# Two-layer transformer trunk with adaptive norm modulation, attention and feed-forward

A Trainium2 kernel in Tile, and a series of changes to it. Each change is traced through the code, then its result is given.

The kernel keeps the residual `x` as eight 128-row chunks in on-chip memory and passes it through two layers, each with a mixing block and a feed-forward block. `ada_col` computes 96 modulation columns on the Vector engine from streamed weights and the activated conditioning vector `c_s`; they supply the norm scales, the shifts and the residual gates. Weights and activations are split into a high and a low part, and `mm3` issues three matmuls per product into PSUM banks drawn from two pools of four. `prefetch` and `take` stream weight units through the rotating `raw`, `whi` and `wlo` tiles. The framework derives dependencies and semaphores from tile accesses, and `pin` additionally keeps chosen instructions in program order.

## The inputs

The reference program's inputs, by name, type and shape:

~~~text
x: float32 [1, 512, 1024]
c: float32 [1, 1024]
ada_w: float32 [2, 1024, 6144]
ada_b: float32 [2, 6144]
norm_mix_g: float32 [2, 1024]
norm_ffn_g: float32 [2, 1024]
ev_w_in: float32 [1, 1024, 2560]
ev_conv_w: float32 [1, 4, 512]
ev_conv_b: float32 [1, 512]
ev_wa: float32 [1, 8, 64, 64]
ev_ba: float32 [1, 512]
ev_wx: float32 [1, 8, 64, 64]
ev_bx: float32 [1, 512]
ev_lam: float32 [1, 512]
ev_qn_g: float32 [1, 64]
ev_kn_g: float32 [1, 64]
ev_w_out: float32 [1, 1024, 1024]
od_w_in: float32 [1, 1024, 1536]
od_qn_g: float32 [1, 64]
od_kn_g: float32 [1, 64]
od_sinks: float32 [1, 16]
od_w_out: float32 [1, 1024, 1024]
ffn_w_gate: float32 [2, 1024, 2816]
ffn_w_up: float32 [2, 1024, 2816]
ffn_conv_w: float32 [2, 3, 2816]
ffn_conv_b: float32 [2, 2816]
ffn_w_down: float32 [2, 2816, 1024]
~~~

## The kernel

This version passes the check below. Parts that the changes do not touch are left out, as marked.

~~~python
from contextlib import ExitStack
import numpy as np
import concourse.bass as bass
import concourse.tile as tile
from concourse import mybir
from concourse._compat import with_exitstack
F32 = mybir.dt.float32
F32R = mybir.dt.float32r
BF16 = mybir.dt.bfloat16
AF = mybir.ActivationFunctionType
ALU = mybir.AluOpType
P = 128
S = 512
D = 1024
KC = D // P
NB = S // P
DFF = 2816
NFF = DFF // P
PLAIN = (NFF, 4)
PAIRS = [tuple(range(n, NFF, 2)) for n in PLAIN]
NWS = [4 * len(p) + 3 for p in PAIRS]
DOWN_AT = ((9, 17), (10, 18))
EPS = 1e-6
NEG = -1.0e30
_COLS = {}
_n = 0
for _name, _w in (
    ("ada_b0", 48), ("nmg0", 8), ("pad", 8), ("ada_b1", 48), ("nmg1", 8), ("nfg0", 8), ("nfg1", 8),
    ("lam", 4), ("cw", 16), ("cb", 4), ("ba", 4), ("bx", 4),
    ("qg0", 1), ("kg0", 1), ("qg1", 1), ("kg1", 1),
    ("fw0", 66), ("fw1", 66), ("fb0", 22), ("fb1", 22), ("sinks", 16),
# ... lines 32 to 34 left out
NCOLS = _n
UNITS = {}
# ... lines 37 to 45 left out
NUNITS = _u
# ... lines 47 to 49 left out
ADA_STEPS = (0, 1, 2, 1, 1)
FULL = slice(0, S)
HALVES = (slice(0, S // 2), slice(S // 2, S))
@with_exitstack
def trunk(ctx, tc, xT, cvec, cols, adaw, wu, ws, w6, gate, cst, cstb, outT):
    nc = tc.nc
    V, A, PE = nc.vector, nc.scalar, nc.tensor
    const = ctx.enter_context(tc.tile_pool(name="const", bufs=1))
    wpool = ctx.enter_context(tc.tile_pool(name="wpool", bufs=4))
    work = ctx.enter_context(tc.tile_pool(name="work", bufs=2))
    pmm = ctx.enter_context(tc.tile_pool(name="pmm", bufs=4, space=bass.MemoryType.PSUM))
    paux = ctx.enter_context(tc.tile_pool(name="paux", bufs=8 - 4, space=bass.MemoryType.PSUM))
    def mm_bank(name):
        return pmm.tile([P, 512], F32, tag="mm", name=name)
    def aux_bank(name):
        return paux.tile([P, 512], F32, tag="aux", name=name)
    def bank(sel, name):
        return aux_bank(name) if sel else mm_bank(name)
    def raw_tile(name):
        return wpool.tile([P, 1024], F32, tag="raw", name=name, bufs=3)
    def pin(i):
        return tc.keep_in_program_order(i)
    c_s = const.tile([P, D], F32, name="c_s")
    col = const.tile([P, NCOLS], F32, name="col")
    x = const.tile([P, KC, S], F32, name="x")
    hpool = ctx.enter_context(tc.tile_pool(name="hpool", bufs=1))
    def h_tiles(name):
        return [hpool.tile([P, KC, S], F32R, tag=f"h{i}", name=f"{name}_{i}") for i in range(2)]
    hh, hl = h_tiles("h0")
    cs = const.tile([P, 128 + 256 + 66], F32, name="cs")
    csb = const.tile([P, 256], BF16, name="csb")
    ident = cs[:, 0:128]
    eblk = cs[:, 128:194]
    mask1 = cs[:, 194:450]
    identb = csb[:, 0:128]
    maskb = csb[:, 128:256]
    ones = const.tile([P, P], F32, name="ones")
    zero = const.tile([P, 1], F32, name="zero")
    epst = const.tile([P, 1], F32, name="epst")
    gg = const.tile([P, 2], F32, name="gg")
    s8 = const.tile([P, 8], F32, name="s8")
    nsink = const.tile([P, 16], F32, name="nsink")
    dummy = const.tile([P, 1], F32, name="dummy")
    nsh = const.tile([P, KC], F32, name="nsh")
    c_row = const.tile([1, D], F32, name="c_row")
    nc.sync.dma_start(c_row, cvec)
    V.memset(ones, 1.0 / D)
    V.memset(zero, 0.0)
    V.memset(epst, EPS)
    def head_sums(st, s, c, i=0, first=True, last=True):
        PE.matmul(st[32 * c:32 * c + 32], eblk[:, 32 - i:64 - i], s, start=first, stop=last,
                  tile_position=(0, 32 * c))
    def head_columns(dst, st, nc_, name):
        n = 32 * nc_
        msb = work.tile([P, S], F32, tag="sd", name=f"msb_{name}", bufs=1)
        V.tensor_copy(msb[:n], st[:n])
        tq = aux_bank(f"tq_{name}")
        for t in range(NB):
            PE.transpose(tq[:, t * P:t * P + n], msb[:n, t * P:(t + 1) * P], ident[:n, :n])
        tv = tq.rearrange("p (t c i) -> p t c i", t=NB, c=4)[:, :, :nc_, :dst.shape[3]]
        A.activation(dst, tv, AF.Sqrt, bias=epst)
        V.reciprocal(dst, dst)
    def head_spread(b, d, c):
        e = work.tile([P, NB, P], F32, tag="sq", name=f"e_{c}")
        ev = e.rearrange("p t (i k) -> p t i k", i=2)
        src = d[:, :, c, 0:2].unsqueeze(3).to_broadcast([P, NB, 2, 64])
        A.activation(ev, src, AF.Copy)
        for t in range(NB):
            PE.matmul(b[:, t * P:(t + 1) * P], e[:, t], ident, start=True, stop=True)
    def C(name, i=0, w=1):
        o, n = _COLS[name]
        assert i + w <= n
        return col[:, o + i:o + i + w]
    def fetch(i):
        raw = raw_tile(f"raw_{i}")
        nc.sync.dma_start(raw, wu[i])
        return raw
    def prep(i, raw=None, pin=lambda i: i, into=None):
        raw = raw or fetch(i)
        if into is None:
            into = [wpool.tile([P, 1024], F32R, tag=t, name=f"{t}_{i}") for t in ("whi", "wlo")]
        hi, lo = into
        pin(A.activation(hi, raw, AF.Copy))
        pin(V.tensor_tensor(out=lo, in0=raw, in1=hi.bitcast(F32), op=ALU.subtract))
        return hi, lo
# ... lines 135 to 137 left out
    def prep_spare(keys, tiles):
        for i, key in enumerate(keys):
            pending.remove(key)
            spare[key] = prep(key, into=[t[:, i] for t in tiles])
    def prefetch(ahead, pin=lambda i: i):
        while pending and len(ready) < ahead:
            key = pending.pop(0)
            ready[key] = prep(key, None, pin)
    def take(key, ahead=3, pin=lambda i: i):
        if key in spare:
            return spare.pop(key)
        prefetch(1, pin)
        r = ready.pop(key)
        prefetch(ahead, pin)
        return r
    def unit(name, i=0):
        return UNITS[name] + i
    def split(dst_hi, dst_lo, src, pin=lambda i: i):
        pin(A.activation(dst_hi, src, AF.Copy))
        pin(V.tensor_tensor(out=dst_lo, in0=src, in1=dst_hi.bitcast(F32), op=ALU.subtract))
    def copy(on_act, dst, src):
        if on_act:
            A.activation(dst, src, AF.Copy)
        else:
            V.tensor_copy(dst, src)
    def mm3(out, whi, wlo, rhi, rlo, first, last):
        PE.matmul(out, whi, rhi, start=first, stop=False)
        PE.matmul(out, whi, rlo, start=False, stop=False)
        return PE.matmul(out, wlo, rhi, start=False, stop=last)
    ada = const.tile([P, 2, 48], F32, name="ada")
    gs = const.tile([P, 4, KC], F32, name="gs")
    ada_q = [(l, s, m) for l in range(2) for s in (1, 0, 2, 4, 3, 5) for m in range(8)][16:]
    def ada_load(l, s, m):
        t = wpool.tile([P, 1024], F32, tag="adaw", name=f"adaw_{l}_{s}_{m}", bufs=2)
        nc.sync.dma_start(t, adaw[l, s * 8 + m])
        return t
    def ada_col(l, s, m, t):
        return V.tensor_tensor_reduce(
            out=t, in0=t, in1=c_s, scale=1.0, scalar=C(f"ada_b{l}", s * 8 + m),
            op0=ALU.mult, op1=ALU.add, accum_out=ada[:, l, s * 8 + m:s * 8 + m + 1])
    def ada_step(n=1):
        for _ in range(n):
            if ada_q:
                q = ada_q.pop(0)
                t = ada_load(*q)
                with tc.high_priority(offset=-100):
                    pin(ada_col(*q, t))
    def ada_need(l, s):
        while any(q[0] == l and q[1] == s for q in ada_q):
            ada_step()
    def ada_ap(l, s, m, w=1):
        return ada[:, l, s * 8 + m:s * 8 + m + w]
    def make_gs(l, ffn, m=0, w=KC):
        g = C(("nfg" if ffn else "nmg") + str(l), m, w)
        V.scalar_tensor_tensor(
            out=gs[:, 2 * l + ffn, m:m + w], in0=ada_ap(l, 4 if ffn else 1, m, w), scalar=1.0,
            in1=g, op0=ALU.add, op1=ALU.mult)
    class Norm:
        def __init__(self, l, ffn):
            self.l, self.ffn, self.tag = l, ffn, f"{l}_{ffn}"
            self.acc = work.tile([P, S], F32, tag="acc", name=f"acc_{self.tag}", bufs=1)
            self.r = None
            self.place = None
        def square(self, m, sl, pin=lambda i: i):
            if m == 0:
                A.activation(self.acc[:, sl], x[:, 0, sl], AF.Square)
                return
            s = work.tile([P, S], F32, tag="sq", name=f"sq_{self.tag}_{m}_{sl.start}")
            pin(A.activation(s[:, sl], x[:, m, sl], AF.Square))
            V.tensor_tensor(out=self.acc[:, sl], in0=self.acc[:, sl], in1=s[:, sl], op=ALU.add)
        def rstd(self, sl, parts=None, pin=lambda i: i, b=None):
            parts = parts or [self.acc[:, sl]]
            self.b = b or aux_bank(f"ms_{self.tag}_{sl.start}")
            n = 2 * len(parts)
            for i, a_ in enumerate(parts):
                for j in range(2):
                    k = 2 * i + j
                    pin(PE.matmul(self.b[:, j:j + 1], a_[:, j * P:(j + 1) * P], ones[:, 0:1], start=k == 0, stop=k == n - 1))
            self.d = work.tile([P, 2], F32, tag="sd2", name=f"sd_{self.tag}_{sl.start}")
            pin(A.activation(self.d, self.b[:, 0:2], AF.Sqrt, bias=epst))
            pin(V.reciprocal(self.d, self.d))
        def spread(self, pin=lambda i: i):
            for j in range(2):
                pin(PE.matmul(self.b[:, 256 + j * P:256 + (j + 1) * P], self.d[:, j:j + 1].to_broadcast([P, P]), ident,
                              start=True, stop=True))
            return self.b[:, 256:512]
        def keep(self, b, sl, pin=lambda i: i):
            if self.r is None:
                self.r = work.tile([P, S], F32, tag="rstd", name=f"rstd_{self.tag}", bufs=1)
            pin(A.activation(self.r[:, sl], b, AF.Copy))
        def chunk(self, m, sl, r=None, pin=lambda i: i, between=lambda: None, then=lambda w: None):
            l, ffn = self.l, self.ffn
            if self.place is None:
                t = work.tile([P, S], F32, tag="ht", name=f"ht_{self.tag}_{m}_{sl.start}")[:, sl]
            else:
                t = self.place(m, sl)
            pin(V.scalar_tensor_tensor(out=t, in0=x[:, m, sl], scalar=gs[:, 2 * l + ffn, m:m + 1],
                                       in1=self.r[:, sl] if r is None else r, op0=ALU.mult, op1=ALU.mult))
            w = between()
            sh = ada_ap(l, 3 if ffn else 0, m)
            pin(A.activation(hh[:, m, sl], t, AF.Identity, bias=sh))
            then(w)
            pin(V.scalar_tensor_tensor(out=hl[:, m, sl], in0=t, scalar=sh, in1=hh[:, m, sl].bitcast(F32),
                                       op0=ALU.add, op1=ALU.subtract))
            return w
        def half(self, sl, pin=lambda i: i):
            with tc.high_priority():
                b = self.spread(pin)
                for m in range(KC):
                    self.chunk(m, sl, b)
        def start(self, sl, pin=lambda i: i):
            with tc.high_priority():
                self.rstd(sl, None, pin)
    def preload(func):
        pin(A.activation(dummy, epst, func))
    def proj(bank, w, sl=FULL):
        for k in range(KC):
            ws = slice(k * P, (k + 1) * P)
            mm3(bank[:, sl], w[0][:, ws], w[1][:, ws], hh[:, k, sl], hl[:, k, sl], k == 0, k == KC - 1)
    def add_x(bank, l, s, m, sl):
        V.scalar_tensor_tensor(out=x[:, m, sl], in0=bank[:, sl], scalar=ada_ap(l, s, m), in1=x[:, m, sl],
                               op0=ALU.mult, op1=ALU.add)
    keep = ctx.enter_context(tc.tile_pool(name="keep", bufs=1))
    def kept(name, shape, dtype=F32R):
        return [keep.tile(shape, dtype, tag=f"y{i}", name=f"{name}_{i}") for i in range(2)]
    lay0 = ExitStack()
    pers = lay0.enter_context(tc.tile_pool(name="l0", bufs=1))
    q2 = [pers.tile([P, 4, S], F32R, name=f"q0_{i}") for i in range(2)]
    k2 = [pers.tile([P, 4, S], F32R, name=f"k0_{i}") for i in range(2)]
    kl = [pers.tile([P, 4, S], F32R, name=f"kl0_{i}") for i in range(2)]
    xcs = pers.tile([P, 2, 2, S], F32R, tag="v", name="xcs")
    rkq = pers.tile([P, NB, 4, 4], F32, name="rkq")
    nrq = pers.tile([P, NB, 4, 4], F32, name="nrq")
    first_w = kept("first_w", [P, 2, D], F32)
    first = {}
    def load_first(s, m):
        t = first_w[s][:, m % 2]
        nc.sync.dma_start(t, adaw[0, s * 8 + m])
        first[s, m] = t
    def first_col(s, m):
        return pin(ada_col(0, s, m, first[s, m]))
    qk_raw = {}
    def fetch_qk(m):
        load_first(1, m)
        load_first(0, m)
        qk_raw[m] = fetch(pending.pop(0))
    nc.gpsimd.dma_start(col[:, :64], cols[:, :64])
    nc.gpsimd.dma_start(cs[:, 0:128], cst[:, 0:128])
    for m in range(0, KC, 2):
        nc.sync.dma_start(x[:, m:m + 2], xT[:, m:m + 2])
    fetch_qk(0)
    fetch_qk(1)
    nrm = Norm(0, 0)
    ms = aux_bank("ms0")
    warm = aux_bank("warm")
    def busy(n):
        for _ in range(n):
            pin(PE.matmul(warm[:, :P], ones, ones, start=True, stop=True))
    busy(8)
    for i in range(2):
        cb = mm_bank(f"c{i}")
        pin(PE.matmul(cb, ones[0:1], c_row[:, i * S:(i + 1) * S], start=True, stop=True))
        pin(A.activation(c_s[:, i * S:(i + 1) * S], cb, AF.Silu, scale=float(D)))
    busy(12)
    with tc.high_priority():
        for m in range(0, KC, 2):
            s = wpool.tile([P, 2, S], F32, tag="whi", name=f"sq0_{m}")
            pin(A.activation(s, x[:, m:m + 2], AF.Square))
            pin(V.tensor_tensor(out=s[:, 0], in0=s[:, 0], in1=s[:, 1], op=ALU.add))
            for j in range(NB):
                pin(PE.matmul(ms[:, j:j + 1], s[:, 0, j * P:(j + 1) * P], ones[:, 0:1], start=m + j == 0,
                              stop=m + j == KC - 2 + NB - 1))
            busy(3)
        preload(AF.Sqrt)
        sd = work.tile([P, NB], F32, tag="sd2", name="sd0")
        pin(A.activation(sd, ms[:, 0:NB], AF.Sqrt, bias=epst))
        first_col(1, 0)
        make_gs(0, 0, 0, 1)
        pin(V.reciprocal(sd, sd))
        first_col(0, 0)
        rb = aux_bank("rb0")
        for j in range(NB):
            pin(PE.matmul(rb[:, j * P:(j + 1) * P], sd[:, j:j + 1].to_broadcast([P, P]), ident, start=True, stop=True))
        busy(4)
        def first_weights():
            raw = qk_raw.pop(0)
            whi, wlo = (wpool.tile([P, 1024], F32R, tag=n, name=f"{n}_0") for n in ("whi", "wlo"))
            pin(V.tensor_copy(whi, raw))
            return whi, wlo, raw
        whi, wlo, raw = nrm.chunk(0, FULL, rb, pin, first_weights, lambda w:
                                  pin(V.tensor_tensor(out=w[1], in0=w[2], in1=w[0].bitcast(F32), op=ALU.subtract)))
        nrm.keep(rb, FULL, pin)
    def rg_tile(name):
        return pers.tile([P, S], F32, tag="rg", name=name, bufs=8)
    banks = [bank(b >= 4, f"qk{b}") for b in range(8)]
    def qk(m, w):
        for b in range(8):
            ws = slice(b * P, (b + 1) * P)
            mm3(banks[b], w[0][:, ws], w[1][:, ws], hh[:, m], hl[:, m], False, m == KC - 1)
    for a_, b_ in ((whi, hh), (wlo, hh), (whi, hl)):
        for b in range(8):
            PE.matmul(banks[b], a_[:, b * P:(b + 1) * P], b_[:, 0], start=a_ is whi and b_ is hh, stop=False)
    fetch_qk(2)
    for m in range(1, KC):
        first_col(1, m)
        make_gs(0, 0, m, 1)
        first_col(0, m)
        w = nrm.chunk(m, FULL, None, pin, lambda: prep(unit("l0_qk", m), qk_raw.pop(m), pin))
        if m == 1:
            nc.sync.dma_start(col[:, 64:], cols[:, 64:])
            nc.sync.dma_start(cs[:, 128:], cst[:, 128:])
            nc.sync.dma_start(csb, cstb)
        if m + 2 < KC:
            fetch_qk(m + 2)
        if m == 4:
            sp = softplus_exp(nc, const, C("lam", 0, 4))
            preload(AF.Sqrt)
        qk(m, w)
    prefetch(2)
    kraw = [rg_tile(f"kraw{c}") for c in range(4)]
    qlo = keep.tile([P, 4, S], F32R, tag="y0", name="qlo")
    st, done = None, []
    for pair in ((0, 1), (4, 5), (2, 3), (6, 7)):
        s = {}
        for b in pair:
            c = b % 4
            s[b] = work.tile([P, S], F32, tag="ht" if b < 4 else "sq", name=f"sqk_{b}", bufs=2)
            A.activation(s[b], banks[b], AF.Square)
            if b < 4:
                split(q2[0][:, c], qlo[:, c], banks[b])
            else:
                copy(c % 2, kraw[c], banks[b])
        if st is None:
            st = aux_bank("st")
        for b in pair:
            first = (b + 4) % 8 not in done
            done.append(b)
            head_sums(st, s[b], b % 4, 2 if b < 4 else 0, first, not first)
    for dst, src in ((q2[1][64:128], q2[0][64:128]), (q2[1][0:64], qlo[64:128]), (q2[0][64:128], qlo[0:64])):
        nc.gpsimd.dma_start(dst, src)
# ... lines 378 to 382 left out
    for c in range(4):
        b = aux_bank(f"rk{c}")
        head_spread(b, rkq, c)
        kn = work.tile([P, S], F32, tag="ht", name=f"kn_{c}")
# ... lines 387 to 394 left out
    for pair in ((0, 1), (2, 3)):
        r, ig, a, xc, bg, ge = {}, {}, {}, {}, {}, {}
        for c in pair:
            bx = mm_bank(f"xr{c}")
            proj(bx, take(unit("l0_xr", c)))
            ada_step(ADA_STEPS[1])
# ... lines 401 to 405 left out
        for c in pair:
# ... lines 407 to 410 left out
            gw = work.tile([P, 2, 256], F32R, tag="sq", name=f"gw{c}")
# ... lines 412 to 452 left out
    wts = [hpool.tile([P, KC * S], F32, tag=f"h{i}", name=f"wt_{i}") for i in range(2)]
    slots = [wts[0][:, o:o + 1280] for o in (0, 1280, 2560)] + [wts[1][:, 2048 + o:2048 + o + 1280] for o in (0,)]
    vp = wts[1][:, 0:2048].rearrange("p (t n) -> p t n", t=NB)
    v = pers.tile([P, NB, 512], F32, tag="v", name="v0")
# ... lines 457 to 462 left out
    def v_steps():
        for t in range(NB):
            V.tensor_tensor(out=v[:, t], in0=v[:, t], in1=vp[:, t], op=ALU.subtract)
# ... lines 466 to 508 left out
    def out_m(w, l, m, srch, srcl, sl=FULL, mid=None):
        b = aux_bank(f"o{l}_{m}_{sl.start}")
        for k in range(4):
            ws = slice((m % 2) * 512 + k * P, (m % 2) * 512 + (k + 1) * P)
            i = mm3(b[:, sl], w[0][:, ws], w[1][:, ws], srch[:, k, sl], srcl[:, k, sl], k == 0, k == 3)
            if mid and k == 0:
                mid(i)
        add_x(b, l, 2, m, sl)
        return i
    def out_unit(w, l, u, srch, srcl, sl=FULL, nrm=None):
        for m in (2 * u, 2 * u + 1):
            out_m(w, l, m, srch, srcl, sl)
            if nrm is not None:
                nrm.square(m, sl)
    def tail(nrm, run, ms, before=lambda: None):
        for m in ms:
            run(m, HALVES[0])
            nrm.square(m, HALVES[0], pin)
        preload(AF.Sqrt)
        before()
        def spread(i):
            pin(i)
            nrm.half(HALVES[0], pin)
        cut = len(ms) // 2
        for m in ms[:cut]:
            last = run(m, HALVES[1])
        pin(last)
        nrm.start(HALVES[0], pin)
        for m in ms[:cut]:
            nrm.square(m, HALVES[1], pin)
        for m in ms[cut:]:
            run(m, HALVES[1], spread if m == ms[-1] else None)
            nrm.square(m, HALVES[1], pin)
# ... lines 542 to 570 left out
    def proj2(pairs, sl):
        for k in range(KC):
            ws = slice(k * P, (k + 1) * P)
            for b, w in pairs:
                mm3(b[:, sl], w[0][:, ws], w[1][:, ws], hh[:, k, sl], hl[:, k, sl], k == 0, k == KC - 1)
    def ffn(l, nrm, nxt=None, before=None, after=None, b11=None, b21=None):
        LO, HI = HALVES
        steps = PAIRS[l]
        NST, PL = len(steps), PLAIN[l]
        with tc.tile_pool(name=f"ffn{l}", bufs=2) as pool:
            G, ah, al = nc.gpsimd, {}, {}
            def act_tiles(name, shape=(P, S), dtype=F32R):
                return [pool.tile(list(shape), dtype, tag=t, name=f"{t}{name}", bufs=8 if NST else 9) for t in ("ah", "al")]
            def finish(f, bg, bu, sign):
                t = pool.tile([P, S], F32, tag="gt", name=f"gt{l}_{f}")
# ... lines 586 to 590 left out
                def close():
                    V.scalar_tensor_tensor(out=t, in0=bu, scalar=sign, in1=t, op0=ALU.mult, op1=ALU.mult)
                    ah[f], al[f] = act_tiles(f"{l}_{f}")
                    split(ah[f], al[f], t)
# ... lines 595 to 605 left out
            class Item:
                def __init__(self, name, src, tag, width=1024, plus=None, base=None, lead=16):
                    self.name, self.src, self.tag, self.width, self.plus, self.base = name, src, tag, width, plus, base
                    self.lead, self.at = lead, None
                    self.left = 1
                    self.t = self.sums = self.w = None
                    if base is not None:
                        base[0].left += 1
                        base[1].left += 1
                def room(self):
                    n, r = rings[self.tag]
                    return len(r) < n or r[-n].left == 0
                def tile(self):
                    assert self.room(), self.name
                    rings[self.tag][1].append(self)
                    bufs = rings[self.tag][0]
                    p = wpool if self.tag in ("raw", "adaw") else pool
                    self.t = p.tile([P, 1024], F32, tag=self.tag, name=f"r_{self.name}", bufs=bufs)
                def load(self):
                    if self.t is None and self.base is None:
                        self.tile()
                        i = nc.sync.dma_start(self.t[:, :self.width], self.src)
                        if NST:
                            pin(i)
                def sum(self):
# ... lines 631 to 636 left out
                    elif self.base is not None:
                        for b in self.base:
                            b.sum()
                        self.tile()
# ... lines 641 to 643 left out
                def prep(self, pin=lambda i: i):
                    if self.w is not None:
                        return
                    self.sum()
                    rings["w"][1].append(Held(self))
                    n = self.width
                    hi, lo = (wpool.tile([P, 1024], F32R, tag=t, name=f"{t}_{self.name}") for t in ("whi", "wlo"))
                    split(hi[:, :n], lo[:, :n], self.t[:, :n], pin)
                    self.w = hi, lo
                    self.left -= 1
            class Held:
                def __init__(self, item=None):
                    self.left = 1
                    if item is not None:
                        item.held = self
# ... lines 659 to 667 left out
            def pair_of(t):
                return [t[:, i] for i in range(2)]
            if NST:
                n1 = pair_of(pool.tile([P, 2, 4, 256], F32R, tag="n1", name=f"n1_{l}", bufs=1))
            ks = [slice(0, 4), slice(4, 8)]
            p11, p21, p22, t4 = ([h[:, ks[k], sl] for h in (hh, hl)] for k, sl in ((0, LO), (1, LO), (1, HI), (0, HI)))
            def add_to(a, b):
                for i in range(2):
                    G.dma_start(a[i], b[i], accum_op=ALU.add)
            def split_form(dst, src, neg=False):
                for i in range(2):
                    hi, lo = (d[:, 2 * i:2 * i + 2] for d in dst)
                    pin(A.activation(hi, src[i], AF.Copy, scale=-1.0 if neg else 1.0))
                    if neg:
                        pin(V.scalar_tensor_tensor(out=lo, in0=src[i], scalar=-1.0, in1=hi.bitcast(F32),
                                                   op0=ALU.mult, op1=ALU.subtract))
                    else:
                        pin(V.tensor_tensor(out=lo, in0=src[i], in1=hi.bitcast(F32), op=ALU.subtract))
            def twos(t):
                return [t[:, 2 * i:2 * i + 2] for i in range(2)]
            st = [{} for _ in range(NST)]
            def product(i, slot):
                w, b = blocks[i][slot].w, forms[slot]
                for j in range(2):
# ... lines 692 to 706 left out
                    if slot == "A":
                        s["p1"] = work.tile([P, S], F32, tag="sq", name=f"p1_{l}_{i}_{j}")
                        A.activation(s["p1"][:, LO], y[:, LO], AF.Copy)
                    elif slot == "F":
                        s["p5"] = work.tile([P, S], F32, tag="ht", name=f"p5_{l}_{i}_{j}")
# ... lines 712 to 721 left out
            def out_x(b, m, sl):
                add_x(b, l, 5, m, sl)
                if nxt is None:
                    nc.sync.dma_start(outT[:, m, sl], x[:, m, sl])
                elif sl is FULL:
                    nxt.square(m, sl)
            def down(gi, m, w):
                b = bank(m % 2 and not NST, f"d{l}_{gi}_{m}")
                for k in range(8):
                    o = slice(k * P, (k + 1) * P)
                    mm3(b, w[0][:, o], w[1][:, o], ah[8 * gi + k], al[8 * gi + k], k == 0, k == 7)
                add_x(b, l, 5, m, FULL)
            part = {}
            def down_part(m, w):
                part[m] = bank(m >= 2, f"d{l}_2_{m}")
                for k in range(4):
                    o = slice((m % 2) * 512 + k * P, (m % 2) * 512 + (k + 1) * P)
                    mm3(part[m], w[0][:, o], w[1][:, o], ah[16 + k], al[16 + k], k == 0, False)
            def down_rest(w):
                for m in range(4):
                    for k in range(2):
                        o = slice(m * 256 + k * P, m * 256 + (k + 1) * P)
                        mm3(part[m], w[0][:, o], w[1][:, o], ah[20 + k], al[20 + k], False, k == 1)
                    out_x(part[m], m, FULL)
            def down_last(m, w, sls, mid=None):
                for sl in sls:
                    b = bank(m % 2, f"d{l}_2_{m}_{sl.start}")
                    for k in range(6):
                        o = slice(k * P, (k + 1) * P)
                        i = mm3(b[:, sl], w[0][:, o], w[1][:, o], ah[16 + k][:, sl], al[16 + k][:, sl], k == 0, k == 5)
                        if mid and k == 1:
                            mid(i)
                    out_x(b, m, sl)
                return i
            order = []
            clock = [0.0]
            def job(it, run, us, done=True):
                if it.at is None:
                    it.at = clock[0]
                clock[0] += us
                order.append((it, run, done))
            def slot(i, n):
                job(blocks[i][n], lambda w: product(i, n), 2.8)
            def plain(f):
                b = {}
                def run(n, w):
                    b[n] = bank(n == "u", f"{n}{l}_{f}")
                    proj(b[n], w)
                    if n == "u":
                        finish(f, b["g"], b["u"], 1.0)()
                        if l == 0:
                            ada_step(3)
                for n in ("g", "u"):
                    job(Item(f"{n}{l}_{f}", wu[UNITS[f"{n}{l}"] + f], "raw"), lambda w, n=n: run(n, w), 5.5)
            def downs(gi):
                for m in range(KC):
                    job(Item(f"d{l}_{gi}_{m}", wu[UNITS[f"d{l}"] + 8 * gi + m], "raw"),
                        lambda w, m=m: down(gi, m, w), 5.5)
# ... lines 780 to 813 left out
            def loads(c):
                now, full = order[c][0].at, set()
                for it in list(to_load):
                    if it.at - it.lead > now:
                        break
                    if it.t is None and (it.tag in full or not it.room()):
                        full.add(it.tag)
                        continue
                    it.load()
                    to_load.remove(it)
            def sums(c, most=99):
                now = order[c][0].at
                for it in list(to_sum):
                    if it.at - (it.lead - 5 if it.plus is not None else 12) > now or most == 0:
                        break
                    if not it.sums:
# ... lines 830 to 835 left out
            def preps(c):
                for it, _, _ in order[c:c + 4]:
                    r = rings["w"][1]
                    if it.w is None:
                        if len(r) >= 4 and r[-4].left or it.t is None and not it.room():
                            break
                        it.prep()
# ... lines 843 to 851 left out
            if NST:
                n2, t3 = (pair_of(t) for t in kept(f"forms{l}", [P, 2, 4, 256]))
                forms = {"A": p11, "B": t3, "C": p22, "D": t4, "E": p21, "F": n1, "G": n2}
                f11, f21 = twos(b11), twos(b21)
                def shift(t, ms, sign):
                    for i, m in enumerate(ms):
                        pin(A.activation(t[i // 2][:, i % 2], t[i // 2][:, i % 2], AF.Identity,
                                         bias=ada_ap(l, 3, m) if sign > 0 else nsh[:, m:m + 1], scale=sign))
                def make_n1():
                    for a, b in zip(f11, b12):
                        pin(V.tensor_tensor(out=a, in0=a, in1=b, op=ALU.subtract))
                    split_form(n1, f11)
                    shift(b22, range(4, 8), 1.0)
                def make_n2():
                    for a, b in zip(f11, b22):
                        pin(V.tensor_tensor(out=a, in0=a, in1=b, op=ALU.add))
                    split_form(n2, f11, True)
                    shift(b12, range(4), -1.0)
                    shift(f21, range(4, 8), -1.0)
                def add_up():
                    add_to(b22, b12)
                    add_to(f11, f21)
                def make_late():
                    split_form(t3, b22)
                    split_form(t4, f11)
# ... lines 877 to 887 left out
                if done:
                    it.held.left = 0
                if c in todo:
                    todo[c]()
                if l == 0 and c == 4:
                    ada_need(0, 5)
            if nxt is None:
                return None
            pending.extend(unit_order(1))
            prep_spare([unit("l1_v", u) for u in range(2)], kept("spare1", [P, 2, 1024]))
            for it in last[2:]:
                it.prep()
            prefetch(2)
            tail(nxt, lambda m, sl, mid=None: down_last(m, last[m - 4].w, (sl,), mid), (KC - 2, KC - 1), before)
            return after()
    nrm1 = Norm(1, 0)
    def before_l1():
        ada_need(1, 1)
        ada_need(1, 0)
        make_gs(1, 0)
    def kv_start():
        kb = [mm_bank(f"k1_{c}") for c in range(2)]
        vb = [bank(t >= 2, f"v1_{t}") for t in range(NB)]
        kw = [take(unit("l1_k", c), 1, pin) for c in range(2)]
        vw = [take(unit("l1_v", u)) for u in range(2)]
        for sl in HALVES:
            if sl is HALVES[1]:
                nrm1.start(sl)
                nrm1.half(sl)
                prefetch(2)
            proj2(list(zip(kb, kw)), sl)
            for t in (0, 1) if sl is HALVES[0] else (2, 3):
                ts = slice(t * P, (t + 1) * P)
                for k in range(KC):
                    w, ws = vw[k // 4], slice(k % 4 * 256, (k % 4 + 1) * 256)
                    mm3(vb[t][:, :256], hh[:, k, ts], hl[:, k, ts], w[0][:, ws], w[1][:, ws], k == 0, k == KC - 1)
        return kb, vb
    hh, hl = h_tiles("h1")
# ... lines 926 to 928 left out
    fx = ctx.enter_context(tc.tile_pool(name="fx", bufs=1))
    b11, b21 = (fx.tile([P, 4, 256], F32, name=n) for n in ("b11", "b21"))
    lay1 = ExitStack()
    pl = lay1.enter_context(tc.tile_pool(name="l1", bufs=1))
    q2 = [pl.tile([P, KC, S], F32R, name=f"q1_{i}") for i in range(2)]
    oh, ol = q2
    kh, kl = kept("k1", [P, 4, S])
    v1 = pl.tile([P, NB, 256], F32, name="v1")
    rk = pl.tile([P, NB, 2, 2], F32, name="rk1")
    nrq = [pl.tile([P, NB, 4, 2], F32, name=f"nrq1_{i}") for i in range(2)]
    kraw = pl.tile([P, 2, S], F32, tag="sc", name="kraw1", bufs=3)
    st = aux_bank("stk1")
    s = [work.tile([P, S], F32, tag="sq", name=f"sqk1_{c}", bufs=2) for c in range(2)]
# ... lines 942 to 944 left out
    for c in range(2):
        head_sums(st, s[c], c)
    head_columns(rk, st, 2, "k1")
    V.tensor_scalar(out=nsink, in0=C("sinks", 0, 16), scalar1=-1.0, scalar2=None, op0=ALU.mult)
    for t in range(NB):
        V.tensor_copy(v1[:, t], vb[t][:, :256])
    for c in range(2):
        b = aux_bank(f"rk1_{c}")
        head_spread(b, rk, c)
        kn = work.tile([P, S], F32, tag="ht", name=f"kn1_{c}")
# ... lines 955 to 962 left out
    def swa_s(kv, n):
        c = kv // 2
        nk = 128 if n == 0 else 256
        k0 = (n - 1) * P if n else 0
        qs = slice(n * P, (n + 1) * P)
        sb = [aux_bank(f"s{kv}_{n}_{i}") for i in range(2)]
        def sv(g):
            return sb[g % 2][:, (g // 2) * 256:(g // 2) * 256 + nk]
        for g in range(4):
            q = q2[g % 2][:, 2 * kv + g // 2, qs]
            PE.matmul(sv(g), q, kh[:, kv, k0:k0 + nk], start=True, stop=False)
            PE.matmul(sv(g), q, kl[:, kv, k0:k0 + nk], start=False, stop=True)
        sc = pl.tile([P, 4, 257], F32, tag="sc", name=f"sc{kv}_{n}", bufs=3)
        m8 = pl.tile([P, 12], F32, tag="m8", name=f"m8{kv}_{n}", bufs=3)
        ks = slice(256 - nk, 256)
        nc.gpsimd.tensor_copy(sc[:, :, 256:257], nsink[:, 4 * kv:4 * kv + 4].unsqueeze(2))
        for g in range(4):
            h = 4 * kv + g
            V.tensor_tensor_reduce(
                out=sc[:, g, ks], in0=sv(g), in1=mask1[:, ks], scale=nrq[h // 8][:, n, h // 2 % 4, h % 2:h % 2 + 1],
                scalar=nsink[:, h:h + 1], op0=ALU.add, op1=ALU.min, accum_out=m8[:, g:g + 1])
        for g in range(4):
            A.activation(sc[:, g, 256 - nk:257], sc[:, g, 256 - nk:257], AF.Exp, bias=m8[:, g:g + 1], scale=-1.0,
                         accum_out=m8[:, 4 + g:5 + g])
        V.reciprocal(m8[:, 8:12], m8[:, 4:8])
        for g in range(2):
            V.tensor_scalar(out=sc[:, g, ks], in0=sc[:, g, ks], scalar1=m8[:, 8 + g:9 + g], scalar2=None, op0=ALU.mult)
        nc.gpsimd.tensor_tensor(out=sc[:, 2:4, ks], in0=sc[:, 2:4, ks],
                                in1=m8[:, 10:12].unsqueeze(2).to_broadcast([P, 2, nk]), op=ALU.mult)
        state["s", kv, n] = sc
    def swa_t(kv, n):
        sc = state.pop(("s", kv, n))
        nkb = 1 if n == 0 else 2
        pt = [pl.tile([P, S], F32, tag="pt", name=f"pt{kv}_{n}_{i}", bufs=8) for i in range(nkb)]
        for kb_ in range(nkb):
            tb = mm_bank(f"pt{kv}_{n}_{kb_}")
            o = 256 - (nkb - kb_) * P
            for g in range(4):
                PE.transpose(tb[:, g * P:(g + 1) * P], sc[:, g, o:o + P], ident)
            copy((1, 0)[kb_], pt[kb_], tb)
        state["p", kv, n] = pt
    def swa_o(pair, n):
        pt = [state.pop(("p", 2 * pair + i, n)) for i in range(2)]
        nkb = 1 if n == 0 else 2
        qs = slice(n * P, (n + 1) * P)
        ov = mm_bank(f"ov{pair}_{n}")
        for kb_ in range(nkb):
            t = n - nkb + 1 + kb_
            for i in range(2):
                vs = slice((2 * pair + i) * 64, (2 * pair + i) * 64 + 64)
                PE.matmul(ov[i * 64:i * 64 + 64], v1[:, t, vs], pt[i][kb_], start=kb_ == 0, stop=kb_ == nkb - 1,
                          tile_position=(0, i * 64))
        cs_ = slice(4 * pair, 4 * pair + 4)
        split(oh[:, cs_, qs], ol[:, cs_, qs], ov.rearrange("p (g q) -> p g q", g=4))
    stq = {}
    def q_proj(c):
        half, cc = c // 4, c % 4
        if cc == 0:
            stq[0] = aux_bank(f"stq1_{half}")
        b = mm_bank(f"q1_{c}")
        proj(b, take(unit("l1_q", c)))
        s = work.tile([P, S], F32, tag="sq", name=f"sqq1_{c}", bufs=2)
        A.activation(s, b, AF.Square)
        for i in range(2):
            rows, other = slice(i * 64, i * 64 + 64), slice(64 - i * 64, 128 - i * 64)
            split(q2[i][rows, c], q2[i][other, c], b[rows])
        if c % 2 == 0:
            stq[1] = s
            return
        head_sums(stq[0], stq[1], cc - 1)
        head_sums(stq[0], s, cc)
        if cc < 3:
            return
        hs = nrq[half]
        head_columns(hs, stq[0], 4, f"q1_{half}")
        V.tensor_scalar(out=hs, in0=hs, scalar1=-1.0, scalar2=None, op0=ALU.mult)
    for c in range(4):
        q_proj(c)
    ada_need(1, 2)
    steps = [(2 * pair + i, n) for pair in range(2) for n in range(NB) for i in range(2)]
    DT, DO = 2, 3
    for i in range(16 + DO):
        if i > DO and (i - DO) % 2:
            swa_o(steps[i - DO][0] // 2, steps[i - DO][1])
        if DT <= i < 16 + DT:
            swa_t(*steps[i - DT])
# ... lines 1049 to 1057 left out
    make_gs(1, 1)
    V.tensor_scalar(out=nsh, in0=ada_ap(1, 3, 0, KC), scalar1=-1.0, scalar2=None, op0=ALU.mult)
    nrm = out_tail(1, oh[:, 4:8], ol[:, 4:8], kept("spare2", [P, 2, 1024]), lambda m, sl: (b11, b21)[m // 4][:, m % 4])
    lay1.close()
    ffn(1, nrm, b11=b11, b21=b21)
def unit_order(l):
    def w(name, idx):
        return [UNITS[name] + i for i in idx]
    order = []
    if l == 0:
# ... lines 1068 to 1070 left out
        order += w("l0_v", range(4)) + w("l0_outA", range(4)) + w("l0_outB", range(4))
    else:
        order += w("l1_k", range(2)) + w("l1_v", range(2)) + w("l1_q", range(8))
        order += w("l1_outA", range(4)) + w("l1_outB", range(4))
# ... lines 1075 to 1077 left out
def softplus_exp(nc, pool, lam):
    V, A = nc.vector, nc.scalar
    t = pool.tile([P, 5, 4], F32, name="sp_t")
    m, e, d = (t[:, i] for i in range(3))
    V.tensor_scalar(out=m, in0=lam, scalar1=-1.0, scalar2=0.0, op0=ALU.mult, op1=ALU.max)
    V.tensor_scalar(out=d, in0=lam, scalar1=0.0, scalar2=2.0, op0=ALU.min, op1=ALU.mult)
    V.tensor_tensor(out=d, in0=d, in1=lam, op=ALU.subtract)
    A.activation(e, d, AF.Exp)
    return t
def softplus8(nc, t, out):
    V = nc.vector
    m, z, d, z2, s = (t[:, i] for i in range(5))
    V.tensor_scalar(out=d, in0=z, scalar1=2.0, scalar2=None, op0=ALU.add)
    V.reciprocal(d, d)
    V.tensor_tensor(out=z, in0=z, in1=d, op=ALU.mult)
    V.tensor_tensor(out=z2, in0=z, in1=z, op=ALU.mult)
    V.tensor_scalar(out=s, in0=z2, scalar1=1.0 / 17.0, scalar2=None, op0=ALU.mult)
    for k in (15, 13, 11, 9, 7, 5, 3):
        V.scalar_tensor_tensor(out=s, in0=s, scalar=1.0 / k, in1=z2, op0=ALU.add, op1=ALU.mult)
    V.scalar_tensor_tensor(out=s, in0=s, scalar=1.0, in1=z, op0=ALU.add, op1=ALU.mult)
    V.scalar_tensor_tensor(out=s, in0=s, scalar=2.0, in1=m, op0=ALU.mult, op1=ALU.add)
    V.tensor_scalar(out=out[:, 0:4], in0=s, scalar1=8.0, scalar2=None, op0=ALU.mult)
    V.tensor_scalar(out=out[:, 4:8], in0=s, scalar1=-8.0, scalar2=None, op0=ALU.mult)
def _layout(i):
    f = {k: np.asarray(v) for k, v in i.items()}
    def colmat(v):
        return np.ascontiguousarray(v.reshape(-1, P).T)
    parts = {
        "pad": np.zeros((P, 8), np.float32),
        "cw": colmat(f["ev_conv_w"][0].reshape(-1)), "cb": colmat(f["ev_conv_b"][0]),
        "ba": colmat(f["ev_ba"][0]), "bx": colmat(f["ev_bx"][0]), "lam": colmat(f["ev_lam"][0]),
        "qg0": np.tile(f["ev_qn_g"][0], 2)[:, None], "kg0": np.tile(f["ev_kn_g"][0], 2)[:, None],
        "qg1": np.tile(f["od_qn_g"][0], 2)[:, None], "kg1": np.tile(f["od_kn_g"][0], 2)[:, None],
# ... lines 1111 to 1121 left out
    def mblocks(w):
        k, n = w.shape
        return w.reshape(k // P, P, n // P, P).transpose(2, 1, 0, 3).reshape(n // P, P, k)
    def pairs(w):
        b = mblocks(w)
        return b.reshape(b.shape[0] // 2, 2, P, -1).transpose(0, 2, 1, 3).reshape(b.shape[0] // 2, P, -1)
    def kmajor(w, per):
        k, n = w.shape
        return w.reshape(k // P // per, per, P, n).transpose(0, 2, 1, 3).reshape(k // P // per, P, per * n)
# ... lines 1131 to 1173 left out
def kernel(**inputs):
# ... lines 1175 to 1178 left out
    for name, a in _layout(inputs).items():
        a = np.ascontiguousarray(a)
        arrays[name] = a
        args.append(nc.dram_tensor(name, a.shape, mybir.dt.from_np(a.dtype), kind="ExternalInput").ap())
    args.append(nc.dram_tensor("outT", (P, KC, S), F32, kind="ExternalOutput").ap())
# ... lines 1184 to 1189 left out
~~~

## The check

Each version is built for the chip and then run in the instruction-level simulator with its race detector on. The run must end, and the outputs must be finite and agree with the reference within bounds. A version can fail by a data race (a PSUM bank conflict among them), a semaphore race, a deadlock, NaN or inf, wrong values, a read of memory that it has not written, or a refusal by the build. The simulator fills memory that was never written with NaN and refuses most reads of bytes that still belong to an earlier tile. Tile gives a tile its slot at its first write; tiles of one tag take their slots in the order in which the code first writes them, while other ready work may be reordered; a deadlock over slots is found when the kernel is built.

## Change 1, to the kernel above

~~~diff
--- before.py
+++ after.py
@@ -91,8 +91,7 @@
     nsink = const.tile([P, 16], F32, name="nsink")
     dummy = const.tile([P, 1], F32, name="dummy")
     nsh = const.tile([P, KC], F32, name="nsh")
-    c_row = const.tile([1, D], F32, name="c_row")
-    nc.sync.dma_start(c_row, cvec)
+    nc.sync.dma_start(c_s, cvec.to_broadcast([P, D]))
     V.memset(ones, 1.0 / D)
     V.memset(zero, 0.0)
     V.memset(epst, EPS)
@@ -287,28 +286,29 @@
         nc.sync.dma_start(x[:, m:m + 2], xT[:, m:m + 2])
     fetch_qk(0)
     fetch_qk(1)
+    pin(A.activation(c_s, c_s, AF.Silu))
+    preload(AF.Sqrt)
     nrm = Norm(0, 0)
     ms = aux_bank("ms0")
     warm = aux_bank("warm")
     def busy(n):
         for _ in range(n):
             pin(PE.matmul(warm[:, :P], ones, ones, start=True, stop=True))
-    busy(8)
-    for i in range(2):
-        cb = mm_bank(f"c{i}")
-        pin(PE.matmul(cb, ones[0:1], c_row[:, i * S:(i + 1) * S], start=True, stop=True))
-        pin(A.activation(c_s[:, i * S:(i + 1) * S], cb, AF.Silu, scale=float(D)))
-    busy(12)
+    busy(34)
     with tc.high_priority():
+        acc = None
         for m in range(0, KC, 2):
             s = wpool.tile([P, 2, S], F32, tag="whi", name=f"sq0_{m}")
             pin(A.activation(s, x[:, m:m + 2], AF.Square))
             pin(V.tensor_tensor(out=s[:, 0], in0=s[:, 0], in1=s[:, 1], op=ALU.add))
-            for j in range(NB):
-                pin(PE.matmul(ms[:, j:j + 1], s[:, 0, j * P:(j + 1) * P], ones[:, 0:1], start=m + j == 0,
-                              stop=m + j == KC - 2 + NB - 1))
-            busy(3)
-        preload(AF.Sqrt)
+            if m in (2, 4):
+                pin(V.tensor_tensor(out=s[:, 0], in0=s[:, 0], in1=acc, op=ALU.add))
+            acc = s[:, 0]
+            if m >= 4:
+                for j in range(NB):
+                    pin(PE.matmul(ms[:, j:j + 1], acc[:, j * P:(j + 1) * P], ones[:, 0:1], start=m + j == 4,
+                                  stop=m + j == KC - 2 + NB - 1))
+                busy(m // 2 - 2)
         sd = work.tile([P, NB], F32, tag="sd2", name="sd0")
         pin(A.activation(sd, ms[:, 0:NB], AF.Sqrt, bias=epst))
         first_col(1, 0)
@@ -318,7 +318,7 @@
         rb = aux_bank("rb0")
         for j in range(NB):
             pin(PE.matmul(rb[:, j * P:(j + 1) * P], sd[:, j:j + 1].to_broadcast([P, P]), ident, start=True, stop=True))
-        busy(4)
+        busy(2)
         def first_weights():
             raw = qk_raw.pop(0)
             whi, wlo = (wpool.tile([P, 1024], F32R, tag=n, name=f"{n}_0") for n in ("whi", "wlo"))
@@ -897,7 +897,7 @@
             prep_spare([unit("l1_v", u) for u in range(2)], kept("spare1", [P, 2, 1024]))
             for it in last[2:]:
                 it.prep()
-            prefetch(2)
+            prefetch(1)
             tail(nxt, lambda m, sl, mid=None: down_last(m, last[m - 4].w, (sl,), mid), (KC - 2, KC - 1), before)
             return after()
     nrm1 = Norm(1, 0)
~~~

The change fills `c_s` by a broadcast DMA with an in-place Silu, adds the first three square tiles on the Vector engine before the `ms` matmuls, redistributes the warm-up matmuls and shortens one prefetch. Two things are to be checked: whether `ms` receives each of the eight chunks exactly once under one opening `start`, and whether `c_s` holds unscaled Silu values on all partitions before `ada_col` reads it.

At `m = 0` the loop leaves the squares of chunks 0 and 1 in `s[:, 0]` and names it `acc`. `if m in (2, 4)` adds the previous `acc`, so at `m = 4` it covers chunks 0 to 5, and four matmuls put it into columns 0 to 3 of `ms`. At `m = 6` the condition is false, and four matmuls bring chunks 6 and 7. `m + j == 4` holds only for `m = 4`, `j = 0`. By the Trainium skill's page "PSUM — Partial Sum Buffer", that matmul clears the written bits of the bank, so `j` 1 to 3 overwrite and the matmuls of `m = 6` add. `busy` writes `warm`, another bank. Each chunk arrives once.

`cvec.to_broadcast([P, D])` repeats the row on 128 partitions. No 1/D product precedes the pinned in-place Silu, so it needs no scale. The dependencies on `c_s` run from DMA to Silu to `first_col(1, 0)`, which is traced later.

`take` prefetches again after each pop, so with `prefetch(1)` the preparation of `l1_k` 1 moves into the first `take` of `kv_start`, where it is pinned.

Verdict: it passes the check.

Result: the version passed the check.

## Change 2, to the kernel above

~~~diff
--- before.py
+++ after.py
@@ -166,7 +166,8 @@
         return PE.matmul(out, wlo, rhi, start=False, stop=last)
     ada = const.tile([P, 2, 48], F32, name="ada")
     gs = const.tile([P, 4, KC], F32, name="gs")
-    ada_q = [(l, s, m) for l in range(2) for s in (1, 0, 2, 4, 3, 5) for m in range(8)][16:]
+    ada_q = [(l, s, m) for l in range(2) for s in ((2, 5), (1, 0, 2, 4, 3, 5))[l] for m in range(8)]
+    ada_fly = []
     def ada_load(l, s, m):
         t = wpool.tile([P, 1024], F32, tag="adaw", name=f"adaw_{l}_{s}_{m}", bufs=2)
         nc.sync.dma_start(t, adaw[l, s * 8 + m])
@@ -175,6 +176,10 @@
         return V.tensor_tensor_reduce(
             out=t, in0=t, in1=c_s, scale=1.0, scalar=C(f"ada_b{l}", s * 8 + m),
             op0=ALU.mult, op1=ALU.add, accum_out=ada[:, l, s * 8 + m:s * 8 + m + 1])
+    def ada_land():
+        q, t = ada_fly.pop(0)
+        with tc.high_priority(offset=-100):
+            pin(ada_col(*q, t))
     def ada_step(n=1):
         for _ in range(n):
             if ada_q:
~~~

The change rebuilds `ada_q` with only sections 2 and 5 for layer 0, and adds a list `ada_fly` with a function `ada_land`. Two things are to be checked: whether any call of `ada_land` finds an entry in `ada_fly`, and whether every layer-0 column of `ada` that `make_gs` and `Norm.chunk` read is written beforehand.

`ada_fly` starts as an empty list, and the diff adds no `append` to it. `ada_land` is defined below it, and the diff adds no call. Both names are new, so no unchanged line refers to them. The `pop(0)` never executes, and this place is inert.

The old expression dropped its first 16 entries, layer 0's sections 1 and 0, which `load_first` and `first_col` handle, and kept layer 0's sections 2, 4, 3 and 5. The new one lists `(2, 5)` for layer 0: 16 columns instead of 32. Sections 4 and 3, columns 32 to 39 and 24 to 31 of `ada[:, 0]`, lose their `ada_col`. An `ada_need` for them finds no entry and returns.

Layer 0's feed-forward norm needs both. `make_gs` picks section `4 if ffn else 1` to fill row 1 of `gs`; `Norm.chunk` reads that row and then section 3 as `sh`. The section 4 read comes first, on columns of `ada` that nothing has written. A chip would modulate with stale bytes.

Verdict: it reads memory that it has not written, or goes out of bounds.

Result: the version read memory that it had not written, or went out of bounds.

~~~text
RuntimeError: Attempt to read data for sbuf tensor ada_93 (id: 22) accessed memory that's uninitialized
~~~

## Change 3, on top of change 1

~~~diff
--- before.py
+++ after.py
@@ -897,7 +897,7 @@
             prep_spare([unit("l1_v", u) for u in range(2)], kept("spare1", [P, 2, 1024]))
             for it in last[2:]:
                 it.prep()
-            prefetch(1)
+            prefetch(2)
             tail(nxt, lambda m, sl, mid=None: down_last(m, last[m - 4].w, (sl,), mid), (KC - 2, KC - 1), before)
             return after()
     nrm1 = Norm(1, 0)
~~~

The change raises the prefetch before the final `tail` call in `ffn` from one weight unit to two. Two things are to be checked: whether the second unit's `raw`, `whi` and `wlo` tiles get slots whose releases do not depend on later work, and whether the `take` calls in `kv_start` still receive the units they name.

Each `prep` in `prefetch` asks for one `raw`, one `whi` and one `wlo` tile. `raw` has `bufs=3`, and such a tile is read only by the two operations of its own `prep`, so its slot returns without a later matmul. `whi` and `wlo` have the four slots of `wpool`. `tail` receives `m` 6 and 7, which use `last[2].w` and `last[3].w`, so two pairs stay held through it. `prep_spare` passes `into`, so the `l1_v` units sit in `kept` storage. The two prefetched units fill the other two slots: 2 + 2 = 4. `tail` requests neither tag, and its matmuls read nothing that the prefetched units produce.

`prep_spare` has removed the `l1_v` keys from `pending`, so `l1_k` 0 and 1 are the units made ready. The first `take(unit("l1_k", c), 1, pin)` pops unit 0 with one left, and both its inner prefetches do nothing. The second pops unit 1 and then prepares `l1_q` 0, traced after `tail` has issued the last readers of `last[2].w`. The `l1_v` units come from `spare`.

Verdict: it passes the check.

Result: the version passed the check.

## Change 4, to the kernel above

~~~diff
--- before.py
+++ after.py
@@ -1021,18 +1021,16 @@
             stq[0] = aux_bank(f"stq1_{half}")
         b = mm_bank(f"q1_{c}")
         proj(b, take(unit("l1_q", c)))
-        s = work.tile([P, S], F32, tag="sq", name=f"sqq1_{c}", bufs=2)
+        s = work.tile([P, S], F32, tag="sq" if cc < 2 else "ht", name=f"sqq1_{c}", bufs=2)
         A.activation(s, b, AF.Square)
         for i in range(2):
             rows, other = slice(i * 64, i * 64 + 64), slice(64 - i * 64, 128 - i * 64)
             split(q2[i][rows, c], q2[i][other, c], b[rows])
-        if c % 2 == 0:
-            stq[1] = s
-            return
-        head_sums(stq[0], stq[1], cc - 1)
-        head_sums(stq[0], s, cc)
+        stq[1 + cc] = s
         if cc < 3:
             return
+        for i in range(4):
+            head_sums(stq[0], stq[1 + i], i)
         hs = nrq[half]
         head_columns(hs, stq[0], 4, f"q1_{half}")
         V.tensor_scalar(out=hs, in0=hs, scalar1=-1.0, scalar2=None, op0=ALU.mult)
~~~

The change keeps four squared tiles of `q_proj` in `stq`, two tagged `sq` and two `ht`, and issues all four `head_sums` after the fourth projection. Two things are to be checked: whether no tile of either tag needs a held slot before those sums are issued, and whether each `head_sums` pairs its own chunk's square with its own rows of `stq[0]`.

`s` takes tag `sq` for `cc` 0 and 1 and tag `ht` for `cc` 2 and 3, each with `bufs=2`. The four squares stay held until the sums at `cc == 3`, so a group fills two slots of each tag and asks for no third. In between, `q_proj` requests `mm` banks, the `aux` bank `stq[0]` and, through `take`, `raw`, `whi` and `wlo`; `swa_s` uses `aux`, `sc` and `m8`, and `swa_t` and `swa_o` use `pt` and `mm`. The sums read those four squares and the constant `eblk`, and write `stq[0]`, whose first write is now the first sum. No later square stands before them.

`stq[1 + cc] = s` files chunk `cc` under key `cc + 1`, beside the bank under key 0. `head_sums(stq[0], stq[1 + i], i)` therefore sends the square of chunk `i` to rows `32 * i` to `32 * i + 31`. Each call opens with `start=True`, but its rows are exactly one quadrant, and the Trainium skill's page "PSUM — Partial Sum Buffer" confines the clearing to the quadrants that a matmul writes. `head_columns` then reads all four groups of rows.

Verdict: it passes the check.

Result: the version passed the check.

## Change 5, on top of change 1

~~~diff
--- before.py
+++ after.py
@@ -301,14 +301,11 @@
             s = wpool.tile([P, 2, S], F32, tag="whi", name=f"sq0_{m}")
             pin(A.activation(s, x[:, m:m + 2], AF.Square))
             pin(V.tensor_tensor(out=s[:, 0], in0=s[:, 0], in1=s[:, 1], op=ALU.add))
-            if m in (2, 4):
-                pin(V.tensor_tensor(out=s[:, 0], in0=s[:, 0], in1=acc, op=ALU.add))
-            acc = s[:, 0]
-            if m >= 4:
-                for j in range(NB):
-                    pin(PE.matmul(ms[:, j:j + 1], acc[:, j * P:(j + 1) * P], ones[:, 0:1], start=m + j == 4,
-                                  stop=m + j == KC - 2 + NB - 1))
-                busy(m // 2 - 2)
+            for j in range(NB):
+                pin(PE.matmul(ms[:, j:j + 1], s[:, 0, j * P:(j + 1) * P], ones[:, 0:1], start=m + j == 0,
+                              stop=m + j == KC - 2 + NB - 1))
+            busy(3)
+        preload(AF.Sqrt)
         sd = work.tile([P, NB], F32, tag="sd2", name="sd0")
         pin(A.activation(sd, ms[:, 0:NB], AF.Sqrt, bias=epst))
         first_col(1, 0)
~~~

The change returns the sum of squares to four matmuls per pair of chunks into `ms`, with `busy(3)` after each pair and another `preload(AF.Sqrt)` after the loop. Two things are to be checked: whether `ms` accumulates all eight chunks under a single opening `start`, and whether the `whi` slots of the `sq0` tiles are released in time for `first_weights`.

`start=m + j == 0` is true only for the first of 16 matmuls, at `m = 0`, `j = 0`; `stop` is true only at `m = 6`, `j = 3`. The opening matmul writes 128 partitions, so it clears the written bits of all four quadrants of the `ms` bank. `j` 1 to 3 then overwrite columns 1 to 3, and the matmuls of `m` 2, 4 and 6 add where the bits are set. Each `s[:, 0]` holds two chunks, summed by the Vector add that the matmuls depend on, so every column gathers chunks 0 to 7. `busy(3)` uses `start=True` in `warm`, a different bank. The extra `preload` writes only `dummy`.

`wpool` gives `whi` four slots, one per `sq0` tile. `first_weights` asks for a fifth and takes the slot of the tile of `m = 0`. That tile's last readers are its four matmuls, pinned behind `busy(34)`. They need `s`, `ones` and the `ms` bank, and nothing that `first_weights` produces. The slot therefore returns and the copy into `whi` proceeds.

Verdict: it passes the check.

Result: the version passed the check.

## Change 6, on top of change 1

~~~diff
--- before.py
+++ after.py
@@ -286,8 +286,6 @@
         nc.sync.dma_start(x[:, m:m + 2], xT[:, m:m + 2])
     fetch_qk(0)
     fetch_qk(1)
-    pin(A.activation(c_s, c_s, AF.Silu))
-    preload(AF.Sqrt)
     nrm = Norm(0, 0)
     ms = aux_bank("ms0")
     warm = aux_bank("warm")
~~~

The change removes the in-place Silu activation on `c_s` and the `preload(AF.Sqrt)` after it. Two things are to be checked: whether the Sqrt activation that writes `sd` has its activation table loaded without that preload, and whether `c_s` holds the values that `ada_col` must multiply by when it reads them.

`A.activation(sd, ms[:, 0:NB], AF.Sqrt, bias=epst)` names its own function, and the removed `preload(AF.Sqrt)` wrote only `dummy`. The Trainium skill's page "ScalarE: Activation LUTs" states that the compiler back end puts a table load before every activation that needs one. The preload decided only when that load happens, so `sd` keeps its values.

`c_s` is filled by `nc.sync.dma_start(c_s, cvec.to_broadcast([P, D]))`. In the version it starts from, the in-place Silu was the step between this copy and `ada_col`. Now `ada_col` depends directly on the DMA: it reads written bytes in the right order, but `in1=c_s` holds raw `cvec`. All 96 columns of `ada`, 48 per layer, become weights times `cvec` plus bias. An entry of -2 enters as -2, where its Silu is about -0.24.

Those columns feed `gs`, the shifts in `Norm.chunk` and the gates in `add_x`, and through them `x`. No ordering rule is broken; the kernel finishes and writes wrong values to `outT`.

Verdict: it gives wrong values.

Result: the version gave wrong values.

~~~text
output 0 (1, 512, 1024): relative error 1.587e+00 (under 2e-2 is asked for); farthest at (0, 14, 507): 250.9861297607422 for 47.070152282714844
~~~
